# A change to a kernel

A Trainium2 kernel in Tile. Each change is traced through the code before it is run; then its result is given, and at the end why.

## The inputs

From the reference program:

~~~python
D_MODEL = 1024
BATCH = 1
SEQ = 512
DEPTH = 2
CTX_LEN = 256
GRID_W = 64
HEAD_DIM = 64
ROPE_THETA = 10000.0
NORM_EPS = 1e-6
Q_BLOCK = 128
NEG_INF = -1e30
MIX_HEADS = D_MODEL // HEAD_DIM
A_HEADS = MIX_HEADS // 2
A_KV_HEADS = 2
A_GROUP = A_HEADS // A_KV_HEADS
A_Q = A_HEADS * HEAD_DIM
A_KV = A_KV_HEADS * HEAD_DIM
B_HEADS = MIX_HEADS // 2
B_Q_RANK = D_MODEL // 4
B_KV_RANK = D_MODEL // 8
B_NOPE_DIM = 64
B_ROPE_DIM = 32
B_V_DIM = 64
B_QK_DIM = B_NOPE_DIM + B_ROPE_DIM
EVEN_SPLITS = (A_Q, A_Q + A_KV, A_Q + 2 * A_KV, A_Q + 2 * A_KV + B_Q_RANK,
               A_Q + 2 * A_KV + B_Q_RANK + B_KV_RANK)
EVEN_IN = EVEN_SPLITS[-1] + B_ROPE_DIM
EVEN_OUT = A_HEADS * HEAD_DIM + B_HEADS * B_V_DIM
C_GROUPS = MIX_HEADS // 2
C_WIDTH = C_GROUPS * HEAD_DIM
C_CHUNK = 128
D_HEADS = MIX_HEADS // 2
D_KV_HEADS = 2
D_GROUP = D_HEADS // D_KV_HEADS
D_Q = D_HEADS * HEAD_DIM
D_KV = D_KV_HEADS * HEAD_DIM
WINDOW = 128
ODD_IN = ODD_SPLITS[-1] + D_KV
D_FF = 2816
~~~

The reference program's inputs, by name, type and shape:

~~~text
x: float32 [1, 512, 1024]
c: float32 [1, 1024]
ctx: float32 [1, 256, 1024]
c_ctx: float32 [1024]
mod_w: float32 [2, 1024, 6144]
mod_b: float32 [2, 6144]
norm1_g: float32 [2, 1024]
norm2_g: float32 [2, 1024]
ev_w_in: float32 [1, 1024, 1184]
ev_qa_g: float32 [1, 64]
ev_ka_g: float32 [1, 64]
ev_qlat_g: float32 [1, 256]
ev_w_q_up: float32 [1, 256, 768]
ev_kvlat_g: float32 [1, 128]
ev_w_kv_up: float32 [1, 128, 1024]
ev_w_out: float32 [1, 1024, 1024]
od_w_in: float32 [1, 1024, 1792]
od_ln_g: float32 [1, 512]
od_ln_b: float32 [1, 512]
od_sgu_w: float32 [1, 8, 128, 128]
od_sgu_b: float32 [1, 8, 128]
od_sink: float32 [1, 8]
od_w_out: float32 [1, 1024, 1024]
ffn_up: float32 [2, 1024, 5632]
ffn_conv_w: float32 [2, 3, 5632]
ffn_conv_b: float32 [2, 5632]
ffn_down: float32 [2, 2816, 1024]
final_g: float32 [1024]
~~~

## The kernel

This version passes the check below. Parts that the changes do not touch are left out, as marked.

~~~python
from contextlib import ExitStack
import numpy as np
import concourse.bass as bass
import concourse.tile as tile
from concourse import mybir
from concourse.masks import make_identity
from concourse._compat import with_exitstack
F32 = mybir.dt.float32
F32R = mybir.dt.float32r
AF = mybir.ActivationFunctionType
ALU = mybir.AluOpType
AX = mybir.AxisListType
D = 1024
SEQ = 512
CTX = 256
T = SEQ + CTX
KT = D // 128
DFF = 2816
NF = DFF // 128
EPS = 1e-6
NEG = -1e30
LAT = (0, SEQ)
CX = (SEQ, T)
TW = 774
SLAB = 33
UPW = 0.25
HALVES = 5
PTS = 6
CHUNKS = ((4, 4, 4, 4, 3, 3), (4, 4, 4, 4, 4, 2))
AHEAD = ((1, 1, 1, 1, 1, 0), (1, 1, 1, 1, 2, 0))
@with_exitstack
def hybrid_backbone_kernel(ctx: ExitStack, tc: tile.TileContext, A: dict, out: bass.AP, dbg=None):
    nc = tc.nc
    pe, act, dve, pool = nc.tensor, nc.scalar, nc.vector, nc.gpsimd
    cp = ctx.enter_context(tc.tile_pool(name="cp", bufs=1))
    sb = ctx.enter_context(tc.tile_pool(name="sb", bufs=1))
    wp = ctx.enter_context(tc.tile_pool(name="wp", bufs=1))
    pp = ctx.enter_context(tc.tile_pool(name="pp", bufs=1, space=bass.MemoryType.PSUM))
    uid = [0]
    def nm(s):
        uid[0] += 1
        return f"{s}_{uid[0]}"
    def slab(dt=F32):
        return sb.tile([128, TW], dt, tag="slab", name=nm("sl"), bufs=SLAB)
    def half(dt=F32):
        return sb.tile([128, 512], dt, tag="half", name=nm("hf"), bufs=HALVES)
    def ptile():
        return sb.tile([128, 512], F32, tag="pt", name=nm("pt"), bufs=PTS)
    def small(n):
        return sb.tile([128, n], F32, tag="small", name=nm("sm"), bufs=16, padded_shape=[128, 16])
    def two():
        return pp.tile([128, 1024], F32, tag="two", name=nm("tw"), bufs=2)
    def one():
        return pp.tile([128, 512], F32, tag="one", name=nm("on"), bufs=4)
    def big():
        return sb.tile([128, KT * T], F32, tag="big", name=nm("big"), bufs=1)
    def bc(ap):
        return ap.bitcast(F32)
    def pcopy(out, in_):
        pool.tensor_scalar(out=out, in0=in_, scalar1=1.0, scalar2=1.0, op0=ALU.mult, op1=ALU.mult)
    def const(name, shape):
        t = cp.tile(shape, F32, name=nm(name), tag=name)
        nc.sync.dma_start(out=t, in_=A[name])
        return t
    ccol = const("c_cols", [128, KT * 2])
    big0 = big()
    x3 = big0.rearrange("p (k t) -> p k t", k=KT)
    for k in range(KT):
        nc.sync.dma_start(out=x3[:, k, :], in_=A["x_cols"][:, k, :])
    modb = const("mod_b_cols", [128, 2 * 48])
    ng1 = const("norm1_cols", [128, 2 * KT])
    ident = cp.tile([128, 128], F32, name="ident")
    make_identity(nc, ident)
    ones = cp.tile([128, 128], F32, name="ones")
    pool.memset(ones, 1.0)
    mhalf = cp.tile([128, 16], F32, name="mhalf")
    pool.memset(mhalf, -0.5)
    cT = cp.tile([128, KT, 32], F32, name="cT")
    pool.memset(cT, 0.0)
    act.activation(out=cT[:, :, 0:2], in_=ccol.rearrange("p (k s) -> p k s", s=2), func=AF.Silu)
    def raw_tile(n):
        return wp.tile([128, n], F32, tag="raw", name=nm("raw"), bufs=3, padded_shape=[128, 1024])
    def wunit(src, n, parts=None):
        raw = raw_tile(n)
        nc.sync.dma_start(out=raw if parts is None else raw.rearrange("p (m c) -> p m c", m=parts), in_=src)
        h = wp.tile([128, n], F32R, tag="wh", name=nm("wh"), bufs=4, padded_shape=[128, 1024])
        l = wp.tile([128, n], F32R, tag="wl", name=nm("wl"), bufs=4, padded_shape=[128, 1024])
        act.copy(out=h, in_=raw)
        dve.tensor_tensor(out=l, in0=raw, in1=bc(h), op=ALU.subtract)
        return h, l
    def mm3(ps, lhs, rhs, first, last):
        (lh, ll), (rh, rl) = lhs, rhs
        pe.matmul(out=ps, lhsT=lh, rhs=rh, start=first, stop=False)
        pe.matmul(out=ps, lhsT=lh, rhs=rl, start=False, stop=False)
        pe.matmul(out=ps, lhsT=ll, rhs=rh, start=False, stop=last)
    def split(h, l, src, scale=None):
        if scale is None:
            act.activation(out=h, in_=src, func=AF.Identity)
            dve.tensor_tensor(out=l, in0=src, in1=bc(h), op=ALU.subtract)
        else:
            act.activation(out=h, in_=src, func=AF.Identity, scale=scale)
            dve.scalar_tensor_tensor(out=l, in0=src, scalar=scale, in1=bc(h), op0=ALU.mult, op1=ALU.subtract)
    modT = [cp.tile([128, 2, 48], F32, name=f"modT{l}") for l in range(2)]
    def mod_steps(layer, c0s, w):
        M = {}
        run = 1024 // w
        joined = [c0s[i] == c0s[i - 1] + w for i in range(1, 4)]
        def step(k):
            if k == 0:
                M["ps"] = one()
            for i in range(0, 4, run):
                raw = raw_tile(1024)
                if all(joined[i:i + run - 1]):
                    src = A["mod_w"][layer, k * 128:(k + 1) * 128, c0s[i]:c0s[i] + 1024]
                    nc.sync.dma_start(out=raw, in_=src)
                else:
                    for h in range(2):
                        c0 = c0s[i + h * run // 2]
                        nc.sync.dma_start(out=raw[:, h * 512:(h + 1) * 512],
                                          in_=A["mod_w"][layer, k * 128:(k + 1) * 128, c0:c0 + 512])
                for g in range(i, i + run):
                    pe.matmul(out=M["ps"][32 * g:32 * g + 32, :w], lhsT=cT[:, k, :],
                              rhs=raw[:, (g - i) * w:(g - i + 1) * w], start=(k == 0), stop=(k == KT - 1))
        def last():
            nb = w // 128
            ms = half()
            act.copy(out=ms[:, :w], in_=M["ps"][:, :w])
            pt = one()
            for b in range(nb):
                pe.transpose(out=pt[:, b * 128:(b + 1) * 128], in_=ms[:, b * 128:(b + 1) * 128], identity=ident)
            v = pt[:, :w].rearrange("p (b i r) -> p i b r", b=nb, i=4)
            g = 0
            while g < 4:
                n = 1
                while g + n < 4 and joined[g + n - 1]:
                    n += 1
                c = c0s[g] // 128
                for s in range(2):
                    dve.tensor_tensor(
                        out=modT[layer][:, s, c:c + n * nb].rearrange("p (i b) -> p i b", i=n),
                        in0=v[:, g:g + n, :, s],
                        in1=modb[:, layer * 48 + c:layer * 48 + c + n * nb].rearrange("p (i b) -> p i b", i=n),
                        op=ALU.add)
                g += n
        return [lambda k=k: step(k) for k in range(KT)] + [last]
    def mod_late():
        steps = []
        accs = {}
        W = 512
        def mac(j, k):
            if k == 0:
                accs[j] = [half() for _ in range(2 if j < 4 else 1)]
            raw = sb.tile([128, W], F32, tag="pt", name=nm("mraw"), bufs=PTS)
            nc.sync.dma_start(out=raw, in_=A["mod_w"][1, k * 128:(k + 1) * 128, j * W:(j + 1) * W])
            for s, acc in enumerate(accs[j]):
                c = cT[:, k, s:s + 1]
                if k == 0:
                    dve.tensor_scalar_mul(out=acc, in0=raw, scalar1=c)
                else:
                    dve.scalar_tensor_tensor(out=acc, in0=raw, scalar=c, in1=acc, op0=ALU.mult, op1=ALU.add)
        def last(j):
            ps = one()
            for s, acc in enumerate(accs[j]):
                for i in range(4):
                    pe.matmul(out=ps[:, s * 4 + i:s * 4 + i + 1], lhsT=acc[:, i * 128:(i + 1) * 128],
                              rhs=ones[:, 0:1], start=True, stop=True)
            for s in range(len(accs[j])):
                dve.tensor_tensor(out=modT[1][:, s, 4 * j:4 * j + 4], in0=ps[:, s * 4:s * 4 + 4],
                                  in1=modb[:, 48 + 4 * j:52 + 4 * j], op=ALU.add)
        for j in range(12):
            steps += [lambda j=j, k=k: mac(j, k) for k in range(KT)] + [lambda j=j: last(j)]
        return steps
    def gains(layer, base, g, ns=2):
        gt = cp.tile([128, 2, KT], F32, name=nm("gain"), tag=f"gain{layer}{base}")
        for s in range(ns):
            dve.scalar_tensor_tensor(out=gt[:, s, :], in0=modT[layer][:, s, base + 8:base + 16], scalar=1.0,
                                     in1=g[:, layer * KT:(layer + 1) * KT], op0=ALU.add, op1=ALU.mult)
        return gt
    def rstd_rows(x3, a, b, tmp=half, sums=1):
        w, nt = b - a, (b - a) // 128
        accs = []
        for k in range(KT):
            sq = tmp()
            act.activation(out=sq[:, :w], in_=x3[:, k, a:b], func=AF.Square)
            if k < sums:
                accs.append(sq)
            else:
                acc = accs[k % sums]
                (pool if k % sums else dve).tensor_tensor(out=acc[:, :w], in0=acc[:, :w], in1=sq[:, :w], op=ALU.add)
        ps = one()
        for t in range(nt):
            for i, acc in enumerate(accs):
                pe.matmul(out=ps[:, t:t + 1], lhsT=acc[:, t * 128:(t + 1) * 128], rhs=ones[:, 0:1],
                          start=(i == 0), stop=(i == sums - 1))
        ms = small(8)
        dve.tensor_scalar(out=ms[:, :nt], in0=ps[:, :nt], scalar1=1.0 / D, scalar2=EPS, op0=ALU.mult, op1=ALU.add)
        rs = small(8)
        pool.tensor_tensor(out=rs[:, :nt], in0=ms[:, :nt], in1=mhalf[:, :nt], op=ALU.pow)
        dg = tmp()
        for t in range(nt):
            dve.tensor_scalar_mul(out=dg[:, t * 128:(t + 1) * 128], in0=ident, scalar1=rs[:, t:t + 1])
        rb = one()
        for t in range(nt):
            pe.matmul(out=rb[:, t * 128:(t + 1) * 128], lhsT=ones, rhs=dg[:, t * 128:(t + 1) * 128],
                      start=True, stop=True)
        return rb
    def norm_mod(x3, layer, base, g, groups, rbs, zs, ks=range(KT)):
        for (a, b, s), rb in zip(groups, rbs):
            if rb is None:
                rb = rstd_rows(x3, a, b)
            for k in ks:
                zh, zl = zs[k]
                v = half()[:, :b - a]
                dve.scalar_tensor_tensor(out=v, in0=x3[:, k, a:b], scalar=g[:, s, k:k + 1], in1=rb[:, :b - a],
                                         op0=ALU.mult, op1=ALU.mult)
                sh = modT[layer][:, s, base + k:base + k + 1]
                act.activation(out=zh[:, a:b], in_=v, func=AF.Identity, bias=sh)
                dve.scalar_tensor_tensor(out=zl[:, a:b], in0=v, scalar=sh, in1=bc(zh[:, a:b]),
                                         op0=ALU.add, op1=ALU.subtract)
    def tok(z, t):
        return z[0][:, t * 128:(t + 1) * 128], z[1][:, t * 128:(t + 1) * 128]
    def proj(accs, zs, us, src, per, n, ts, ks=range(KT), shared=False):
        for k in ks:
            u = k // per
            if u not in us:
                us[u] = wunit(src[u], per * n)
            h, l = us[u]
            o = (k % per) * n
            for i, t in enumerate(ts):
                (lh, ll), (rh, rl), ps = tok(zs[k], t), (h[:, o:o + n], l[:, o:o + n]), accs[t][:, :n]
                pe.matmul(out=ps, lhsT=lh, rhs=rh, start=(k == 0 and not (shared and i % 2)), stop=False,
                          skip_group_check=shared)
                pe.matmul(out=ps, lhsT=lh, rhs=rl, start=False, stop=False, skip_group_check=shared)
                pe.matmul(out=ps, lhsT=ll, rhs=rh, start=False, stop=(k == KT - 1), skip_group_check=shared)
    def banks(pairs, singles):
        r = []
        for _ in range(pairs):
            b = two()
            r += [b[:, 0:512], b[:, 512:1024]]
        return r + [one() for _ in range(singles)]
    G2 = [LAT + (0,), CX + (1,)]
    G1 = [LAT + (0,)]
    GH = [(0, 256, 0), (256, 512, 0)]
# ... lines 244 to 252 left out
    g1 = cp.tile([128, 2, KT], F32, name="gain1")
    def first_half(h):
        ks = range(4 * h, 4 * h + 4)
        for s in range(2):
            dve.scalar_tensor_tensor(out=g1[:, s, 4 * h:4 * h + 4], in0=modT[0][:, s, 8 + 4 * h:12 + 4 * h], scalar=1.0,
                                     in1=ng1[:, 4 * h:4 * h + 4], op0=ALU.add, op1=ALU.mult)
        norm_mod(x3, 0, 0, g1, G2, rbs, zs, ks)
# ... lines 260 to 270 left out
    def gain_tables(g, gs, sc):
        c = cp.tile([128, 4, 64], F32, name=nm("cg"))
        s = cp.tile([128, 4, 64], F32, name=nm("sg"))
        for dst, tab, gg in ((c, cosh, g), (s, sinh, gs)):
            dve.scalar_tensor_tensor(out=dst, in0=tab.rearrange("p (t d) -> p t d", d=64), scalar=sc,
                                     in1=gg.unsqueeze(1).broadcast_to([128, 4, 64]), op0=ALU.mult, op1=ALU.mult)
        return c, s
    cgq, sgq = gain_tables(qkg[:, 0:64], qkg[:, 64:128], 0.125)
    cgk, sgk = gain_tables(qkg[:, 128:192], qkg[:, 192:256], 1.0)
    gq8 = cp.tile([128, 64], F32, name="gq8")
# ... lines 281 to 294 left out
    def rstd_small(ss, n, dim):
        ms = small(16)
        pool.tensor_scalar(out=ms[:, :n], in0=ss, scalar1=1.0 / dim, scalar2=EPS, op0=ALU.mult, op1=ALU.add)
        rs = small(16)
        pool.tensor_tensor(out=rs[:, :n], in0=ms[:, :n], in1=mhalf[:, :n], op=ALU.pow)
        return rs
    def qk_norm(raw, nh):
        sq = half()
        act.activation(out=sq[:, :nh * 64], in_=raw, func=AF.Square)
        ss = small(16)
        dve.tensor_reduce(out=ss[:, :nh], in_=sq[:, :nh * 64].rearrange("p (h d) -> p h d", d=64), axis=AX.X,
                          op=ALU.add)
        rs = rstd_small(ss[:, :nh], nh, 64)
        r3 = raw.rearrange("p (h d) -> p h d", d=64)
        dve.tensor_tensor(out=r3, in0=r3, in1=rs[:, :nh].unsqueeze(2).broadcast_to([128, nh, 64]), op=ALU.mult)
        return r3
    def qk_finish(dst, r3, nh, t, c, s, gflat):
        if t < 4:
            rope(dst, r3, c[:, t, :], s[:, t, :], nh, 64)
        else:
            dup = dst.shape[2]
            g2 = gflat.unsqueeze(1).unsqueeze(1).broadcast_to([128, nh, dup, 64])
            dve.tensor_tensor(out=dst, in0=r3.unsqueeze(2).broadcast_to([128, nh, dup, 64]), in1=g2, op=ALU.mult)
    krot = [slab()[:, :T].rearrange("p (t h e d) -> p t h e d", t=3, h=2, e=2) for _ in range(2)]
    va = slab()[:, :T].rearrange("p (t h e) -> p t h e", t=6, h=2)
    def gqa_kv(ps, t):
        raw = half()
        act.copy(out=raw[:, :128], in_=ps[:, 0:128])
        v = ps[:, 128:256].rearrange("p (h d) -> p h d", d=64)
        act.copy(out=va[:, t], in_=v)
        r3 = qk_norm(raw[:, :128], 2)
        qk_finish(krot[t // 3][:, t % 3], r3, 2, t, cgk, sgk, qkg[:, 128:192])
# ... lines 327 to 374 left out
    PIECES = ((0, 4), (4, 6))
    class Head:
        pass
    def transposed(srcs):
        ps = one()
        m = srcs[0].shape[-1]
        for t, s in enumerate(srcs):
            pe.transpose(out=ps[:m, t * 128:(t + 1) * 128], in_=s, identity=ident)
        return ps[:m, :len(srcs) * 128]
    def both(src):
        h, l = slab(F32R), slab(F32R)
        for a, b in PIECES:
            split(h[:, a * 128:b * 128], l[:, a * 128:b * 128], transposed([src(t) for t in range(a, b)]))
        return h, l
    def paired(pieces, src):
        q0, q1 = Head(), Head()
        def piece(a, b):
            if a == 0:
                q0.s, q1.s, q1.l = slab(F32R), slab(F32R), slab(F32R)
            c = slice(a * 128, b * 128)
            split(q0.s[:, c], q1.l[:, c], transposed([src(t) for t in range(a, b)]))
        def swap():
            c = slice(0, pieces[-1][1] * 128)
            pcopy(out=q1.s[0:64, c], in_=q0.s[64:128, c])
            pcopy(out=q1.s[64:128, c], in_=q1.l[64:128, c])
            pcopy(out=q0.s[64:128, c], in_=q1.l[0:64, c])
        return (q0, q1), [lambda a=a, b=b: piece(a, b) for a, b in pieces] + [swap]
    def paired_now(pieces, src):
        q0, q1 = Head(), Head()
        q0.s, q1.s = slab(F32R), slab(F32R)
        lo, hi = slice(0, 64), slice(64, 128)
        for a, b in pieces:
            c = slice(a * 128, b * 128)
            ps = transposed([src(t) for t in range(a, b)])
            split(q0.s[lo, c], q0.s[hi, c], ps[lo])
            split(q1.s[hi, c], q1.s[lo, c], ps[hi])
        return q0, q1
    def flat(ap):
        return ap.rearrange("p e d -> p (e d)")
# ... lines 414 to 417 left out
        def piece(j, a, b):
            if a == 0:
                cT2.append((slab(F32R), slab(F32R)))
            h, l = cT2[j]
            ps = transposed([cn[t // 2][:, t % 2, j * 128:(j + 1) * 128] for t in range(a, b)])
            split(h[:, a * 128:b * 128], l[:, a * 128:b * 128], ps, scale=latg[:, j:j + 1])
        def keys(a, b):
            if a == 0:
                L0["k"] = [(slab(F32R), slab(F32R)) for _ in range(2)]
            ps = transposed([krb[:, t] for t in range(a, b)])
            for h, l in L0["k"]:
                c = slice(a * 128, b * 128)
                split(h[64:96, c], l[64:96, c], ps)
        return [lambda j=j, a=a, b=b: piece(j, a, b) for j in range(3) for a, b in PIECES] + \
            [lambda a=a, b=b: keys(a, b) for a, b in PIECES]
    def softmax(ps, p):
        st = small(16)
        dve.tensor_reduce(out=st[:, 0:1], in_=ps, axis=AX.X, op=ALU.max, negate=True)
        act.activation(out=p, in_=ps, func=AF.Exp, bias=st[:, 0:1], accum_out=st[:, 1:2])
        dve.reciprocal(out=st[:, 2:3], in_=st[:, 1:2])
        pool.tensor_scalar(out=p, in0=p, scalar1=st[:, 2:3], scalar2=1.0, op0=ALU.mult, op1=ALU.mult)
    def score_steps(H):
        H.p = []
        def latent(qt):
            s = two()
            H.score(s[:, 0:512], qt, 0, 512)
            H.score(s[:, 512:768], qt, 512, 768)
            p = slab()
            softmax(s[:, :768], p[:, :768])
            H.p.append(p)
        def context():
            s = one()
            H.pc = half()
            for i in range(2):
                H.score(s[:, i * 256:(i + 1) * 256], 4 + i, 512, 768)
            for i in range(2):
                softmax(s[:, i * 256:(i + 1) * 256], H.pc[:, i * 256:(i + 1) * 256])
        return [lambda qt=qt: latent(qt) for qt in range(4)] + [context]
    def evicted(ps, on_dve):
        r = []
        for i, p in enumerate(ps):
            t = ptile()
            if on_dve and i == len(ps) - 1:
                dve.tensor_copy(out=t[:, :p.shape[-1]], in_=p)
            else:
                act.copy(out=t[:, :p.shape[-1]], in_=p)
            r.append(t)
        return r
    def value_steps(H):
        def latent(j):
            if j == 0:
                H.o = one()
            ps = [one(), one()]
            for i, pt in enumerate(ps):
                for qt in range(4):
                    pe.transpose(out=pt[:, qt * 128:(qt + 1) * 128],
                                 in_=H.p[qt][:, (2 * j + i) * 128:(2 * j + i + 1) * 128], identity=ident)
            p2 = evicted(ps, (j + H.par) % 2)
            for i, p in enumerate(p2):
                pe.matmul(out=H.o[64 * i:64 * i + 64, :], lhsT=H.v(2 * j + i), rhs=p, start=(j == 0), stop=(j == 2))
        def emit(ops, a, b):
            if len(yfs) == H.n // 2:
                yfs.append(slab())
            yf, r = yfs[H.n // 2], slice(H.r0, H.r0 + 64)
            act.copy(out=yf[r, a:b], in_=ops[64:128, :])
            dve.tensor_tensor(out=yf[r, a:b], in0=ops[0:64, :], in1=yf[r, a:b], op=ALU.add)
# ... lines 484 to 498 left out
        def __init__(self):
            self.steps = []
        def add(self, t, w, fs):
            self.steps += [(t + w * (i + 0.5) / len(fs), len(self.steps) + i, f) for i, f in enumerate(fs)]
        def run(self):
            for _, _, f in sorted(self.steps, key=lambda e: e[:2]):
                f()
    yfs = []
    def new_head(hd):
        H = Head()
        H.r0 = (hd % 2) * 64
        H.par = hd % 2
        H.n = hd
        return H
    L = Head()
    qs = {}
    def gqa_prep(H, hd):
        H.v = lambda kt: va[:, kt, hd // 4, :]
        def score(ps, qt, a, b):
            q = qs[hd].s[:, qt * 128:(qt + 1) * 128]
            pe.matmul(out=ps, lhsT=q, rhs=k2a[hd // 4][0][:, a:b], start=True, stop=False)
            pe.matmul(out=ps, lhsT=q, rhs=k2a[hd // 4][1][:, a:b], start=False, stop=True)
        H.score = score
    def query_pair(hd, now=False):
        def src(t):
            return qrot[:, t, hd:hd + 2, :].rearrange("p h d -> p (h d)")
        if now:
            qs[hd], qs[hd + 1] = paired_now(PIECES, src)
            return
        (qs[hd], qs[hd + 1]), steps = paired(PIECES, src)
        return steps
    SB = 96 ** -0.5
    L.rt = {}
    def lat_values():
        def step(t):
            if t == 0:
                L.v = big()[:, :6 * 512].rearrange("p (t h e) -> p t h e", t=6, h=8)
                L.wv = wunit(A["ev_w_vup"], 512)
            ps = one()
            mm3(ps, tok(cT2[2], t), L.wv, True, True)
            act.copy(out=L.v[:, t], in_=ps.rearrange("p (h d) -> p h d", d=64))
        return [lambda t=t: step(t) for t in range(6)]
# ... lines 541 to 595 left out
            else:
                dve.tensor_copy(out=H.qh[lo, :T], in_=L.qs[lo, :T])
                dve.tensor_tensor(out=H.ql[lo, :T], in0=L.qs[lo, :T], in1=bc(H.qh[lo, :T]), op=ALU.subtract)
        def rotary(a, b):
            if hd % 4 == 0:
                for n, src in (("h", L.rh), ("l", L.rl)):
                    ps = transposed([flat(bc(src[t // 3][:, t % 3, hd:hd + 4, :])) for t in range(a, b)])
                    if a == 0:
                        L.rt[n] = slab()
                    act.copy(out=L.rt[n][:, a * 128:b * 128], in_=ps)
            c = slice(a * 128, b * 128)
            q = slice((hd % 4) * 32, (hd % 4) * 32 + 32)
            pcopy(out=H.qh[64:96, c], in_=L.rt["h"][q, c])
            pcopy(out=H.ql[64:96, c], in_=L.rt["l"][q, c])
        def score(ps, qt, a, b):
            q = slice(qt * 128, (qt + 1) * 128)
            pe.matmul(out=ps, lhsT=H.qh[0:96, q], rhs=H.kh[0:96, a:b], start=True, stop=False)
            pe.matmul(out=ps, lhsT=H.qh[0:96, q], rhs=H.kl[0:96, a:b], start=False, stop=False)
            pe.matmul(out=ps, lhsT=H.ql[0:96, q], rhs=H.kh[0:96, a:b], start=False, stop=True)
        H.score = score
        return [keys, queries] + [lambda a=a, b=b: rotary(a, b) for a, b in PIECES]
    LAG = 0.2
    query_pair(0, True)
    plan = Plan()
    for hd in range(16):
        H = new_head(hd)
        if hd < 8:
            gqa_prep(H, hd)
        else:
            plan.add(hd - 1, 1, lat_prep(H, hd - 8))
        plan.add(hd, 1, score_steps(H))
        plan.add(hd + 1 + LAG, 1, value_steps(H))
    for hd in (2, 4, 6):
        plan.add(hd - 2, 1, query_pair(hd))
    plan.add(0, 6, [lambda t=t: lat_norm(t) for t in range(6)] + lat_operands())
    plan.add(6, 1, lat_rope())
    plan.add(7, 1, lat_values())
    plan.add(8, 8, [f for j in (1, 2) for f in mod_steps(0, [2048 * j + 512 * i for i in range(4)], 512)])
    plan.run()
    ys = []
    for yf in yfs:
        yh, yl = slab(F32R), slab(F32R)
        split(yh[:, :T], yl[:, :T], yf[:, :T])
        ys.append((yh, yl))
    def out_tiles(x3, src, w, xs, layer, gate, groups, late, tail, shift=(0, 0),
                  fill=lambda n: None):
        nk = len(xs)
        per = 2 if w <= 512 else 1
        us = {}
        def weights(m):
            u = m // per
            if u not in us:
                us[u] = src(u * per)
            h, l = us[u]
            o = (m % per) * w
            return h[:, o:o + w], l[:, o:o + w]
        def part(ps, m, a, b, s):
            h, l = weights(m)
            o = shift[0] if a < SEQ else shift[1]
            for k in range(nk):
                mm3(ps, (h[:, k * 128:(k + 1) * 128], l[:, k * 128:(k + 1) * 128]),
                    (xs[k][0][:, a + o:b + o], xs[k][1][:, a + o:b + o]), k == 0, k == nk - 1)
        def add(ps, m, a, b, s):
            dve.scalar_tensor_tensor(out=x3[:, m, a:b], in0=ps, scalar=modT[layer][:, s, gate + m:gate + m + 1],
                                     in1=x3[:, m, a:b], op0=ALU.mult, op1=ALU.add)
        for m in range(KT - tail):
            bk = banks(1, 0) if len(groups) == 2 else banks(0, 1)
            for ps, (a, b, s) in zip(bk, groups):
                part(ps[:, :b - a], m, a, b, s)
            for ps, (a, b, s) in zip(bk, groups):
                add(ps[:, :b - a], m, a, b, s)
            fill(nk)
        for gi, (a, b, s) in enumerate(late):
            for m in range(KT - tail, KT):
                ps = (one() if gi == 0 else two())[:, :b - a]
                part(ps, m, a, b, s)
                add(ps, m, a, b, s)
    x3 = big().rearrange("p (k t) -> p k t", k=KT)
    for k in range(KT):
        nc.sync.dma_start(out=x3[:, k, :], in_=A["x_cols"][:, k, :])
    out_tiles(x3, lambda m: wunit(A["ev_w_o"][m], 1024), 1024, ys, 0, 16, G2, G2, 0)
    if dbg is not None and "x1" in dbg:
        nc.sync.dma_start(out=dbg["x1"], in_=x3)
    HL, HC = (2, 514), (516, 772)
    def ffn(x3, layer, nt, g2, fill, tail):
        w = nt * 128
        end = HC[1] if nt == 6 else HL[1]
        ns = 2 if nt == 6 else 1
        cw = cp.tile([128, 2 * NF, 4], F32, name=nm("cw"), tag="cw")
        nc.sync.dma_start(out=cw.rearrange("p f c -> p (f c)"), in_=A["conv_cols"][layer])
        csum = cp.tile([128, 2 * NF], F32, name=nm("csum"), tag="csum")
        dve.tensor_tensor(out=csum, in0=cw[:, :, 0], in1=cw[:, :, 1], op=ALU.add)
        dve.tensor_tensor(out=csum, in0=csum, in1=cw[:, :, 2], op=ALU.add)
        groups = G2 if nt == 6 else G1
        zs = []
        for k in range(KT):
            zh, zl = slab(F32R), slab(F32R)
            for a, b, s in groups:
                act.activation(out=zh[:, a:b], in_=x3[:, k, a:b], func=AF.Identity, scale=g2[:, s, k:k + 1])
                dve.scalar_tensor_tensor(out=zl[:, a:b], in0=x3[:, k, a:b], scalar=g2[:, s, k:k + 1],
                                         in1=bc(zh[:, a:b]), op0=ALU.mult, op1=ALU.subtract)
            sh = modT[layer][:, 0:2, 24 + k] if nt == 6 else modT[layer][:, 0, 24 + k:25 + k].broadcast_to([128, 2])
            split(zh[:, w:w + 2], zl[:, w:w + 2], sh)
            zs.append((zh, zl))
        cols = [(0, 512), (512, 770)] if nt == 6 else [(0, 256), (256, 514)]
        rsb = slab()
        us = {}
        acc = {}
        chunks, ahead = CHUNKS[layer], AHEAD[layer]
        order, f0, done = [], 0, 0
        for c, ck in enumerate(chunks):
            while done < f0 + ck + ahead[c]:
                order += [("up", NF + done), ("up", done)]
                done += 1
            n = 2 if ck <= 4 else 1
            order += [("down", f0, ck, m, n) for m in range(0, KT, n)]
            f0 += ck
        units = {}
        asked = [0]
        def weights(key):
            i = order.index(key)
            while asked[0] < min(len(order), i + 3):
                nxt = order[asked[0]]
                if nxt[0] == "up":
                    units[nxt] = wunit(A["ffn_up_w"][layer, nxt[1]], 1024)
                else:
                    _, c0, ck, m, n = nxt
                    units[nxt] = wunit(A["ffn_down_w"][layer, m:m + n, :, c0 * 128:(c0 + ck) * 128].rearrange(
                        "m p c -> p m c"), n * ck * 128, n)
                asked[0] += 1
            return units[key]
        def mms(ps, wu, k, a, b):
            mm3(ps, (wu[0][:, k * 128:(k + 1) * 128], wu[1][:, k * 128:(k + 1) * 128]),
                (zs[k][0][:, a:b], zs[k][1][:, a:b]), k == 0, k == KT - 1)
        def up(f):
            pa, pg = banks(1, 0), banks(0, 2)
            acc[f] = (pg, pa)
            wg, wa = weights(("up", NF + f)), weights(("up", f))
            if f == 0:
                for i, (a, b) in enumerate(cols):
                    for k in range(KT):
                        mms(pg[i][:, :b - a], wg, k, a, b)
                        mms(pa[i][:, :b - a], wa, k, a, b)
            else:
                for ps, wu in ((pg, wg), (pa, wa)):
                    for k in range(KT):
                        for i, (a, b) in enumerate(cols):
                            mms(ps[i][:, :b - a], wu, k, a, b)
        def conv(ps, f):
            n = cols[1][1] - cols[1][0]
            h = slab()
            sm = small(16)
            act.copy(out=sm[:, 0:2], in_=ps[1][:, n - 2:n])
            pool.tensor_scalar(out=sm[:, 2:4], in0=sm[:, 0:2], scalar1=csum[:, f:f + 1], scalar2=cw[:, f, 3:4],
                               op0=ALU.mult, op1=ALU.add)
            r = slab()
            for s, (a, b) in enumerate((HL, HC)[:ns]):
                pool.tensor_scalar(out=h[:, a - 1:b + 1:b + 1 - a], in0=sm[:, s:s + 1].broadcast_to([128, 2]),
                                   scalar1=-1.0, scalar2=1.0, op0=ALU.mult, op1=ALU.mult)
            if nt == 6:
                pool.memset(r[:, HL[1]:HC[0]], 0.0)
                dst = (HL, HC)
            else:
                dst = ((2, 258), (258, 514))
            for i, (a, b) in enumerate(dst):
                dve.tensor_tensor(out=h[:, a:b], in0=ps[i][:, :b - a], in1=rsb[:, cols[i][0]:cols[i][0] + b - a],
                                  op=ALU.mult)
            for s, (a, b) in enumerate((HL, HC)[:ns]):
                act.activation(out=r[:, a:b], in_=h[:, a:b], func=AF.Identity, scale=cw[:, f, 1:2],
                               bias=sm[:, 2 + s:3 + s])
            for t, o in ((0, -1), (2, 1)):
                dve.scalar_tensor_tensor(out=r[:, 2:end], in0=h[:, 2 + o:end + o], scalar=cw[:, f, t:t + 1],
                                         in1=r[:, 2:end], op0=ALU.mult, op1=ALU.add)
            return r
        def gate(f):
            pg, pa = acc.pop(f)
            tg = conv(pg, NF + f)
            act.activation(out=tg[:, 2:end], in_=tg[:, 2:end], func=AF.Silu)
            ta = conv(pa, f)
            dve.tensor_tensor(out=ta[:, 2:end], in0=tg[:, 2:end], in1=ta[:, 2:end], op=ALU.mult)
            uh, ul = slab(F32R), slab(F32R)
            split(uh[:, 2:end], ul[:, 2:end], ta[:, 2:end])
            us[f] = (uh, ul)
        rate, credit = len(fill) / (KT * (NF - chunks[-1]) + 2 * KT * UPW * NF), [0.0]
        def fills(n):
            credit[0] += n * rate
            while credit[0] >= 1 and fill:
                credit[0] -= 1
                fill.pop(0)()
        f0 = done = 0
        for c, ck in enumerate(chunks):
            while done < f0 + ck + ahead[c]:
                up(done)
                if done == 0:
                    for a, b, _ in groups:
                        act.copy(out=rsb[:, a:b], in_=rstd_rows(x3, a, b)[:, :b - a])
                gate(done)
                fills(2 * KT * UPW)
                done += 1
            last = c == len(chunks) - 1
            n = 2 if ck <= 4 else 1
            out_tiles(x3, lambda m: weights(("down", f0, ck, m, n)), ck * 128, [us[f] for f in range(f0, f0 + ck)],
                      layer, 40, groups, G2 if nt == 6 else GH, tail if last else 0, (2, 4), fills)
            f0 += ck
    ffn(x3, 0, 6, gains(0, 24, ng2), mod_late(), 8)
    if dbg is not None and "x2" in dbg:
        nc.sync.dma_start(out=dbg["x2"], in_=x3)
    zs = [(slab(F32R), slab(F32R)) for _ in range(KT)]
    norm_mod(x3, 1, 0, gains(1, 0, ng1), G2, (None, None), zs)
    lnr = slab()
    nc.sync.dma_start(out=lnr[:, 0:512], in_=A["ln_g_rows"])
    lnr2 = slab()
    nc.sync.dma_start(out=lnr2[:, 0:512], in_=A["ln_b_rows"])
    sgub = const("sgu_b_cols", [128, 8])
    sink = const("sink_rows", [128, 8])
    mask = cp.tile([128, 384], F32R, name="mask")
    mk = slab()
    nc.sync.dma_start(out=mk[:, 0:384], in_=A["band_mask"])
    dve.tensor_copy(out=mask, in_=mk[:, 0:384])
    identr = cp.tile([128, 128], F32R, name="identr")
    dve.tensor_copy(out=identr, in_=ident)
    vacc = banks(2, 0)
    proj(vacc, zs, {}, A["od_w_v"], 2, 512, range(4))
    GT = [(0, 3), (3, 6), (6, 8)]
    vln = [(slab(F32R), slab(F32R)) for _ in GT]
    def chunk3(t, c, ga, gb):
        return t[:, :T].rearrange("p (c e) -> p c e", c=4)[:, c, 0:(gb - ga) * 64]
    for t in range(4):
        gv = half()
        act.activation(out=gv, in_=vacc[t], func=AF.Gelu_apprx_tanh)
        st = small(16)
        dve.bn_stats(out=st[:, 0:6], in_=gv)
        dve.bn_aggr(out=st[:, 8:10], in_=st[:, 0:6])
        pool.tensor_scalar(out=st[:, 10:11], in0=st[:, 9:10], scalar1=1.0, scalar2=EPS, op0=ALU.mult, op1=ALU.add)
        pool.tensor_tensor(out=st[:, 11:12], in0=st[:, 10:11], in1=mhalf[:, 0:1], op=ALU.pow)
        dve.tensor_scalar(out=gv, in0=gv, scalar1=st[:, 8:9], scalar2=st[:, 11:12], op0=ALU.subtract, op1=ALU.mult)
        pool.tensor_tensor(out=gv, in0=gv, in1=lnr[:, 0:512], op=ALU.mult)
        pool.tensor_tensor(out=gv, in0=gv, in1=lnr2[:, 0:512], op=ALU.add)
        for (ga, gb), (vh, vl) in zip(GT, vln):
            split(chunk3(vh, t, ga, gb), chunk3(vl, t, ga, gb), gv[:, ga * 64:gb * 64])
    pairs = banks(0, 3)
    proj([pairs[t // 2][:, (t % 2) * 256:(t % 2) * 256 + 256] for t in range(6)], zs, {}, A["od_w_kv"], 4, 256,
         range(6), shared=True)
    krot = [slab()[:, :T].rearrange("p (t h e d) -> p t h e d", t=3, h=2, e=2) for _ in range(2)]
    va = slab()[:, :T].rearrange("p (t h e) -> p t h e", t=6, h=2)
    for t in range(6):
        ps = pairs[t // 2][:, (t % 2) * 256:(t % 2) * 256 + 256]
        v = ps[:, 128:256].rearrange("p (h d) -> p h d", d=64)
        act.copy(out=va[:, t], in_=v)
        dst = krot[t // 3][:, t % 3]
        if t < 4:
            raw = half()
            act.copy(out=raw[:, :128], in_=ps[:, 0:128])
            rope(dst, raw[:, :128].rearrange("p (h d) -> p h d", d=64),
                 cosh[:, t * 64:(t + 1) * 64], sinh[:, t * 64:(t + 1) * 64], 2, 64)
        else:
            for e in range(2):
                act.copy(out=dst[:, :, e, :], in_=ps[:, 0:128].rearrange("p (h d) -> p h d", d=64))
    accs = banks(2, 0)
    proj(accs, zs, {}, A["od_w_q"], 2, 512, range(4))
    k2d = [both(lambda t, h=h: flat(krot[t // 3][:, t % 3, h])) for h in range(2)]
    qd = [slab()[:, :T].rearrange("p (t h d) -> p t h d", t=2, h=6) for _ in range(2)]
    qd.append(slab()[:, :512].rearrange("p (t h d) -> p t h d", t=4, h=2))
    for t in range(4):
        raw = half()
        act.activation(out=raw, in_=accs[t], func=AF.Identity, scale=0.125)
        for ga, gb, q in ((0, 6, qd[t // 2][:, t % 2]), (6, 8, qd[2][:, t])):
            rope(q.unsqueeze(2), raw[:, ga * 64:gb * 64].rearrange("p (h d) -> p h d", d=64),
                 cosh[:, t * 64:(t + 1) * 64], sinh[:, t * 64:(t + 1) * 64], gb - ga, 64)
    uacc = banks(0, 4)
    proj(uacc, zs, {}, A["od_w_u"], 2, 512, range(4))
    gu = [slab() for _ in GT]
    for t in range(4):
        for (ga, gb), g in zip(GT, gu):
            act.activation(out=chunk3(g, t, ga, gb), in_=uacc[t][:, ga * 64:gb * 64], func=AF.Gelu_apprx_tanh)
    ys = []
    def mixing():
        S = Head()
        def mix(kk):
            if kk == 0:
                S.w = wunit(A["sgu_w"], 1024)
            h, l = S.w
            ps = one()
            S.y = half()
            for gi in range(2):
                g = 2 * kk + gi
                o = (g % 3) * 64
                vv = [v[:, :T].rearrange("p (c e) -> p c e", c=4)[:, :, o:o + 64] for v in vln[g // 3]]
                mm3(ps[:, gi * 256:(gi + 1) * 256].rearrange("p (c e) -> p c e", c=4),
                    (h[:, g * 128:(g + 1) * 128], l[:, g * 128:(g + 1) * 128]), vv, True, True)
            for gi in range(2):
                g = 2 * kk + gi
                o = (g % 3) * 64
                dve.scalar_tensor_tensor(out=S.y.rearrange("p (c e) -> p c e", c=4)[:, :, gi * 64:(gi + 1) * 64],
                                         in0=ps[:, gi * 256:(gi + 1) * 256].rearrange("p (c e) -> p c e", c=4),
                                         scalar=sgub[:, g:g + 1],
                                         in1=gu[g // 3][:, :T].rearrange("p (c e) -> p c e", c=4)[:, :, o:o + 64],
                                         op0=ALU.add, op1=ALU.mult)
        def turn(kk):
            pt = one()
            for c in range(4):
                pe.transpose(out=pt[:, c * 128:(c + 1) * 128], in_=S.y[:, c * 128:(c + 1) * 128], identity=ident)
            yh, yl = slab(F32R), slab(F32R)
            split(yh[:, :512], yl[:, :512], pt)
            ys.append((yh, yl))
        return [lambda kk=kk, f=f: f(kk) for kk in range(4) for f in (mix, turn)]
    def half_out(src, ys, m):
        ho = Head()
        def step(k):
            if k == 0:
                ho.w = wunit(src[m], 512)
                ho.ps = one()
            h, l = ho.w
            mm3(ho.ps, (h[:, k * 128:(k + 1) * 128], l[:, k * 128:(k + 1) * 128]),
                (ys[k][0][:, :512], ys[k][1][:, :512]), k == 0, k == 3)
            if k == 3:
                dve.scalar_tensor_tensor(out=x3[:, m, 0:512], in0=ho.ps, scalar=modT[1][:, 0, 16 + m:17 + m],
                                         in1=x3[:, m, 0:512], op0=ALU.mult, op1=ALU.add)
        return [lambda k=k: step(k) for k in range(4)]
    def win_prep(hd, now=False):
        def src(t):
            q = qd[t // 2][:, t % 2, hd:hd + 2] if hd < 6 else qd[2][:, t]
            return q.rearrange("p h d -> p (h d)")
        if now:
            qs[hd], qs[hd + 1] = paired_now(PIECES[:1], src)
            return
        (qs[hd], qs[hd + 1]), steps = paired(PIECES[:1], src)
        return steps
    def win_scores(H, hd):
        kh, kl = k2d[hd // 4]
        H.p = []
        def step(n):
            lo, hi = max(0, n - 1), min(3, n + 1) + 1
            w = (hi - lo) * 128
            mo = (lo - (n - 1)) * 128
            s = two()
            q = qs[hd].s[:, n * 128:(n + 1) * 128]
            sl = s[:, 512 - w:512]
            pe.matmul(out=sl, lhsT=q, rhs=kh[:, lo * 128:hi * 128], start=True, stop=False)
            pe.matmul(out=sl, lhsT=q, rhs=kl[:, lo * 128:hi * 128], start=False, stop=False)
            pe.matmul(out=sl, lhsT=identr, rhs=mask[:, mo:mo + w], start=False, stop=True)
            pe.matmul(out=s[:, 768:769], lhsT=ident, rhs=sink[:, hd:hd + 1], start=True, stop=True)
            pe.matmul(out=s[:, 512:768], lhsT=q, rhs=kh[:, 512:768], start=False, stop=False, skip_group_check=True)
            pe.matmul(out=s[:, 512:768], lhsT=q, rhs=kl[:, 512:768], start=False, stop=True, skip_group_check=True)
            p = slab()
            softmax(s[:, 512 - w:769], p[:, 384 - w:641])
            H.p.append((p, lo, w))
        return [lambda n=n: step(n) for n in range(4)]
    def win_values(H, hd):
        def step(j):
            if j == 0:
                H.o = one()
            ps, rs = [one(), one()], []
            for i, pt in enumerate(ps):
                kt = (4, 0, 2)[j] + i
                qa, qb = (0, 4) if kt > 3 else (max(0, kt - 1), min(3, kt + 1) + 1)
                for n in range(qa, qb):
                    p, lo, w = H.p[n]
                    c = 384 + (kt - 4) * 128 if kt > 3 else 384 - w + (kt - lo) * 128
                    pe.transpose(out=pt[:, n * 128:(n + 1) * 128], in_=p[:, c:c + 128], identity=ident)
                rs.append(slice(qa * 128, qb * 128))
            p2 = evicted([p[:, r] for p, r in zip(ps, rs)], (j + H.par) % 2)
            for i, (p, r) in enumerate(zip(p2, rs)):
                pe.matmul(out=H.o[64 * i:64 * i + 64, r], lhsT=va[:, (4, 0, 2)[j] + i, hd // 4, :],
                          rhs=p[:, :r.stop - r.start], start=(j == 0), stop=(j == 2), skip_group_check=True)
        def last():
            if len(yfs) == H.n // 2:
                yfs.append(slab())
            yf, r = yfs[H.n // 2], slice(H.r0, H.r0 + 64)
            act.copy(out=yf[r, :512], in_=H.o[64:128, :])
            dve.tensor_tensor(out=yf[r, :512], in0=H.o[0:64, :], in1=yf[r, :512], op=ALU.add)
        return [lambda j=j: step(j) for j in range(3)] + [last]
    yfs = []
    win_prep(0, True)
    plan = Plan()
    for hd in range(8):
        H = new_head(hd)
        plan.add(hd, 1, win_scores(H, hd))
        plan.add(hd + 1 + LAG, 1, win_values(H, hd))
        plan.add(1 + hd * 0.9, 0.9, half_out(A["od_w_o"][0], ys, hd))
    for hd in (2, 4, 6):
        plan.add(hd - 2, 1, win_prep(hd))
    plan.add(0, 1, mixing())
    plan.run()
    yds = []
    for yf in yfs:
        yh, yl = slab(F32R), slab(F32R)
        split(yh[:, :512], yl[:, :512], yf[:, :512])
        yds.append((yh, yl))
    out_tiles(x3, lambda m: wunit(A["od_w_o"][1, m:m + 2].rearrange("m p c -> p m c"), 1024, 2), 512, yds, 1, 16, G1, GH, 0)
    if dbg is not None and "x3" in dbg:
        nc.sync.dma_start(out=dbg["x3"], in_=x3)
    ffn(x3, 1, 4, gains(1, 24, ng2, 1), [], 8)
    fg = const("final_cols", [128, KT])
    rbs = [rstd_rows(x3, a, b, slab, 2) for a, b, _ in GH]
    for (a, b, _), rb in zip(GH, rbs):
        rs = slab()[:, :b - a]
        act.copy(out=rs, in_=rb[:, :b - a])
        for k in (6, 0, 2, 4):
            o = slab()[:, :512].rearrange("p (i t) -> p i t", i=2)
            for i in range(2):
# ... lines 997 to 1014 left out
    def lay(a):
        return a.reshape(4, 128, dim).transpose(1, 0, 2).reshape(128, 4 * dim)
    return lay(c), lay(s)
def _cols(v):
    v = np.asarray(v)
    n = v.shape[-1] // 128
    v = v.reshape(v.shape[:-1] + (n, 128))
    return np.moveaxis(v, -1, 0).reshape(128, -1)
def _rows(v):
    v = np.asarray(v).reshape(1, -1)
    return np.broadcast_to(v, (128, v.shape[1]))
def _tok_w(w, per):
    k, n = w.shape
    return w.reshape(k // 128 // per, per, 128, n).transpose(0, 2, 1, 3).reshape(-1, 128, per * n)
def _feat_w(w):
    k, m = w.shape
    return w.reshape(k // 128, 128, m // 128, 128).transpose(2, 1, 0, 3).reshape(m // 128, 128, k)
# ... lines 1032 to 1080 left out
_DBG = None
def _build(arrays, dbg=None):
    import concourse.bacc as _bacc
    nc = _bacc.Bacc("TRN2", target_bir_lowering=False, num_devices=1)
    aps = {k: nc.dram_tensor(f"in_{k}_dram", v.shape, F32, kind="ExternalInput").ap() for k, v in arrays.items()}
    out = nc.dram_tensor("out_0_dram", (128, KT, SEQ), F32, kind="ExternalOutput").ap()
    dd = None
    if dbg:
        dd = {k: nc.dram_tensor(f"dbg_{k}", (128, KT, T), F32, kind="ExternalOutput").ap() for k in dbg}
    with tile.TileContext(nc) as tc:
        hybrid_backbone_kernel(tc, aps, out, dd)
    return nc
def kernel(**inputs):
    from concourse.bass_utils import run_bass_kernel_spmd as _run
    arrays = _layout(inputs)
    nc = _build(arrays)
    r = _run(nc, [{f"in_{k}_dram": v for k, v in arrays.items()}], core_ids=[0])
    o = r.results[0]["out_0_dram"]
    return np.ascontiguousarray(o.transpose(2, 1, 0).reshape(1, SEQ, D))
~~~

## The check

Each version is built for the chip and then run in the instruction-level simulator with its race detector on. The run must end, and the outputs must be finite and agree with the reference within bounds. A version can fail by a data race, a semaphore race, a deadlock, NaN or inf, wrong values, a read of memory that it has not written, or a refusal by the build. The simulator fills memory that was never written with NaN and refuses most reads of bytes that still belong to an earlier tile. Tile gives a tile its slot at its first write; tiles of one tag take their slots in the order in which the code first writes them, while other ready work may be reordered; a deadlock over slots is found when the kernel is built.

## Change 1, to the kernel above

~~~diff
--- before.py
+++ after.py
@@ -23,7 +23,7 @@
 CX = (SEQ, T)
 TW = 774
 SLAB = 33
-UPW = 0.25
+UPW = 1
 HALVES = 5
 PTS = 6
 CHUNKS = ((4, 4, 4, 4, 3, 3), (4, 4, 4, 4, 4, 2))
~~~

### Trace

1. The diff has one hunk. `UPW = 0.25` becomes `UPW = 1`. It enters `rate` in `ffn` and the argument of `fills(2 * KT * UPW)`. It changes no shape, pool tag or bank directly. It changes when, and how many, closures of `mod_late()` are popped, and those use tags "pt", "half", "one" and write `modT[1]`.

2. Layer 1: `ffn(x3, 1, 4, ..., [], 8)` has an empty fill, so rate is 0 and nothing is popped. This closes at once.

3. Layer 0, sizes: `mod_late()` returns 12 * (8 + 1) = 108 steps. The denominator is 8 * (22 - 3) + 2 * 8 * 1 * 22 = 152 + 352 = 504, so rate = 108/504 = 3/14. The calls by chunk are 5, 4, 4, 4, 3, 2 `fills(16)`. After each of the first four groups come eight `fills(4)`, and after the fifth eight `fills(3)`. The last chunk has tail 8, so `range(KT - tail)` is empty. The sum is 352 + 128 + 24 = 504, and in exact arithmetic the 108th step fires on the very last call with credit exactly 1.

4. Does an earlier or later pop upset slots? At most two "half" accumulators live per j, of five. Each `mac` raw tile has its readers in the same step. `last(j)` takes one "one" bank, and pops occur after `gate(done)` or after the adds, so the two gate banks already have their readers issued. This closes.

5. Does floating point reach the 108th pop? No line flushes `fill` after the loop; only `while credit[0] >= 1 and fill` pops. Take u = 2^-55 and q = (2^54 - 1)/7. The double nearest 3/14 is 3q·u, below 3/14 by 3/7 u. One is (14q + 2)u. Write credit as (m, d) for (mq + d)u: `fills(16)` adds (48, 0), `fills(4)` adds (12, 0), and `fills(3)` adds (9, -1) because 9q rounds down to a multiple of 4. A pop subtracts (14, 2). With q = 9 mod 64, each sum is rounded to 8u in [1,2), 16u in [2,4), 32u in [4,8).

6. First trips: (48,0) pops 3, leaving (6,-6); then (12,-12); then (60,-12) ties to (60,-28), pops 4, leaving (4,-36); (10,-42); (2,-50). 17 pops are done. The first `fills(4)` gives (14,-50), which is below 1 and pops nothing. The eight calls end at (14,-50), with 23 pops.

7. Middle: chunk 1 ups end at (10,-74), 37 pops; its tiles end at (8,-72), 44. Chunk 2 ups end at (4,-100), 58; tiles at (2,-98), 65. Chunk 3 ups end at (12,-124), 78; tiles at (10,-122), 85.

8. Last: chunk 4 ups go (58,-122) to (58,-138) by a tie, then (2,-146), (8,-152), (14,-158), 95 pops. Eight `fills(3)` end at (2,-178), 101 pops. Chunk 5: (50,-178) pops 3, leaving (8,-184). Then (56,-184) is just below 4 and pops 3, leaving (14,-190). That is 1 - 192u, below 1. Total pops are 107, and one closure remains.

9. Which closure? It is `last(11)`. Its line `modT[1][:, s, 4 * j:4 * j + 4]` would write columns 44:48 for s = 0. For layer 1 the only other writer shown is `last(j)` with j = 0..10, covering 0:44; the `mod_steps(0, ...)` call shown writes `modT[0]`. A left-out line could only matter if it ran layer 1 mod steps, yet `mod_late` covers all twelve groups itself.

10. Who reads 44:48? Layer 1's `out_tiles` with gate 40 reads `scalar=modT[layer][:, s, gate + m:gate + m + 1]`, with m = 4..7 giving columns 44..47, for every chunk. `modT` is a separately named tile in `cp`, bufs 1, so those bytes have no writer. If the read were let through, the multiply in `add` would carry the NaN fill into `x3[:, 4:8, 0:512]`, and so to the final norm.

11. Does anything else miss data? `gains(1, 24, ng2, 1)` reads 32:40, the shift reads 24:32, and the layer 1 norm and mixing gate read below 24; all are written by j up to 9. No race or slot cycle was found. The forecast is a read of never-written `modT[1]` columns, certain on every schedule because the pop count is fixed at build. NaN in the output would be the consequence if the read were let through, ranked second as a description of the same fault.

Verdict before the run: it reads memory that it has not written, or goes out of bounds (chance of passing: 4 in 100).

### Result

The version read memory that it had not written, or went out of bounds.

~~~text
RuntimeError: Attempt to read data for sbuf tensor modT1_95 (id: 15) accessed memory that's uninitialized
~~~

## Trying a fix

Steps 8 to 10 found this: the message's `modT1_95` carries the name `modT1`, layer 1's modulation tile, whose columns 44:48 await the unpopped `last(11)`. The suffix 95 and id 15 name no column. The repair must drain `fill` whatever the rounding, before layer 1.

~~~diff
--- before.py
+++ after.py
@@ -798,4 +798,6 @@
                       layer, 40, groups, G2 if nt == 6 else GH, tail if last else 0, (2, 4), fills)
             f0 += ck
+        while fill:
+            fill.pop(0)()
     ffn(x3, 0, 6, gains(0, 24, ng2), mod_late(), 8)
     if dbg is not None and "x2" in dbg:
~~~

The loop closes `ffn` after its last chunk, so `last(11)` writes columns 44:48 before layer 1 reads them; layer 1's empty list makes it idle. By the recount one closure is left, taking one "one" bank after the tail's readers are issued. Its accumulator frees one of five "half" slots before `norm_mod`. `UPW = 1` stays. The remaining risk is a slot or ordering fault of the earlier pops that the unwritten read hid, which seems small. Chance of passing: 93 in 100.

The patched version passed the check.

The run confirms that with every closure popped layer 1 finds `modT[1]` written and `UPW = 1` can stay; it does not test which columns were missing, and the patched version was not run on a chip. The patch cures the fault. It gives up only the spreading of what is left, by the recount one closure, now placed after the last tiles. A small margin below 1 in `credit[0] >= 1` is another place for the repair, which was not run.

## Why change 1 failed

The deciding rule is the code's own: only `while credit[0] >= 1 and fill` issues the closures, so a total that is exact on paper need not be reached in rounded sums. The checker's rule on unwritten bytes does the rest. The starting kernel had the same unguarded loop; its rate, 108/240, evidently let the last pop happen.

The fault would also be there on a chip: by the code, four gate columns would hold whatever the SBUF bytes held (not run).

The trace in hindsight. Steps 5 to 9 decided it: no flush, a credit that must reach exactly 1, and `last(11)` as the closure left behind. The recount agrees with the checkpoints of steps 6 to 8. The message settles that `modT1` is read unwritten; it leaves the exact columns to the arithmetic. Step 9 allowed for left-out lines that might write the same columns, and the result shows none protected the read. The NaN in step 11 was named as a consequence of the same fault, and the patched version, which only adds the drain, passes.

To carry over. When a change alters the rate of a floating-point credit that issues required work, or the size or number of the additions to it, check whether a drain follows the loop; if none does, replay the rounded sums to the last call, since an exact total of 108 need not yield 108 pops.
